# A change to a kernel

A Trainium2 kernel in raw Bass. Each change is traced through the code before it is run; then its result is given, and at the end why.

## The inputs

From the reference program:

~~~python
D_MODEL = 1024
BATCH = 1
SEQ = 256
DEPTH = 1
D_MIX = D_MODEL
ATTN_WIDTH = D_MIX // 2
CONV_WIDTH = D_MIX - ATTN_WIDTH
N_HEADS = 8
HEAD_DIM = ATTN_WIDTH // N_HEADS
CONV_KERNEL = 31
MOBA_BLOCK = 256
MOBA_TOPK = 3
Q_CHUNK = 64
ROPE_THETA = 10000.0
D_FF = -(-8 * D_MODEL // (3 * 256)) * 256
EPS = 1e-6
D_IN = 3 * ATTN_WIDTH + 2 * CONV_WIDTH
DEPTH_2 = 2
CHUNK = 64
Q_BLOCK = 128
N_MIXERS = 2
N_HEADS_2 = 16
HEAD_DIM_2 = 64
D_ATT = N_HEADS_2 * HEAD_DIM_2
SSM_GROUP = 16
D_SSM = D_MODEL
N_GROUPS = D_SSM // SSM_GROUP
STATE = 64
_FF_RAW = -(-8 * D_MODEL // 3)
D_FF_2 = -(-_FF_RAW // 256) * 256
N_FOX = (DEPTH_2 + 1) // 2
N_S5 = DEPTH_2 // 2
DT_MIN = 1e-3
DT_MAX = 1e-1
_drawn_inputs = setup_inputs
def setup_inputs(seed=0):
    out = dict(first_inputs(seed))
    for name, value in second_inputs(seed + 1).items():
        if name != "x":
            out[name + "_2"] = value
    return out
def setup_inputs(seed=0):
    import zlib
    import numpy as np
    out = dict(_drawn_inputs(seed))
    spreads = {}
    factors = {'norm1_g': 3.243,
     'glu_b': 3.31,
     'q_norm_g': 8.0,
     'k_norm_g': 8.0,
     'conv_ln_g': 3.288,
     'conv_ln_b': 3.356,
     'norm2_g': 2.704,
     'fox_q_gain_2': 4.9,
     'fox_k_gain_2': 4.862,
     's5_lam_re_2': 200.0,
     'mix_post_gain_2': 12.055,
     'ffn_pre_gain_2': 7.476,
     'ffn_post_gain_2': 42.208,
     's5_log_dt_2': 54.784,
     's5_lam_im_2': 50.032,
     's5_b_re_2': 64.0,
     's5_b_im_2': 64.0,
     's5_c_re_2': 64.0,
     's5_c_im_2': 64.0}
    for name, (base, spread) in spreads.items():
        noise = np.random.default_rng([zlib.crc32(name.encode()), seed]).standard_normal(out[name].shape)
        drawn = base * np.exp(spread * noise) if base else spread * noise
        out[name] = jnp.asarray(drawn.astype(out[name].dtype))
    for name, factor in factors.items():
        out[name] = (out[name] * factor).astype(out[name].dtype)
    return out
~~~

## The kernel

This version passes the check below. Parts that the changes do not touch are left out, as marked.

~~~python
import math
from contextlib import ExitStack
import numpy as np
import concourse.bass as bass
from concourse import mybir
F32 = mybir.dt.float32
F32R = mybir.dt.float32r
BF16 = mybir.dt.bfloat16
ACT = mybir.ActivationFunctionType
ALU = mybir.AluOpType
AX = mybir.AxisListType
P = 128
TOK = 256
RT = TOK // P
D = 1024
KT = D // P
DFF = 2816
FT = DFF // P
FP = FT // 2
EPS = 1e-6
HD = 64
H1 = 8
H2 = 16
AW = H1 * HD
# ... lines 25 to 32 left out
NBLK = NG // GB
UNIT = 2048
# ... lines 35 to 40 stand in the diff
        self.sems = {}
        self.plan_units()
        self.place()
    KINDS = {
        "nat_ready": (("n1", "ao", "f1", "fp", "fo", "f2", "s", "f3"), 2),
        "transposed": (("n1", "ao", "f1", "fp", "fo", "f2", "s", "f3"), 8),
        "high_ready": (("n1", "ao", "f1", "fp", "fo", "f2", "s", "yg", "f3"), 8),
# ... lines 48 to 57 stand in the diff
        "silu": (("f1", "f2", "f3"), FP), "prod": (("f1", "f2", "f3"), FP),
        "ghigh": (("f1", "f2", "f3"), FP), "glow": (("f1", "f2", "f3"), FP),
# ... lines 60 to 64 left out
    def resolve(self, name):
# ... lines 66 to 70 left out
        if kind in ("transposed", "high_ready", "act_ready"):
            counts["ao"] = KT // 2
        return "all_" + kind, sum(counts[s] for s in stages[:stages.index(stage)])
    def sem(self, name):
        shared, _ = self.resolve(name)
        if shared not in self.sems:
            self.sems[shared] = self.ctx.enter_context(self.nc.semaphore(shared))
        return self.sems[shared]
    def past(self, name, value):
        return self.sem(name), self.resolve(name)[1] + value
    def plan_units(self):
        io = self.io
        self.units = []
        self.first = {}
# ... lines 85 to 123 left out
    def place(self):
# ... lines 125 to 129 left out
        def fixed(name, shape, dt):
            nonlocal cur
            t = at(name, shape, dt, cur)
            self.where[name] = cur
            cur += (int(np.prod(shape[1:])) * (2 if dt == BF16 else 4) + 31) // 32 * 32
            return t
        self.where = {}
        self.x = fixed("x_res", [P, RT, D], F32)
        self.nat = fixed("nat", [P, RT, D], F32)
        self.actH = fixed("actH", [P, KT, TOK], F32R)
        self.actL = fixed("actL", [P, KT, TOK], F32R)
        self.wraw = fixed("wraw", [P, RAW, UNIT], F32)
        self.whi = fixed("whi", [P, RING, UNIT], F32R)
        self.wlo = fixed("wlo", [P, RING, UNIT], F32R)
        self.gb = [fixed(f"postgain{i}", [P, D], F32) for i in range(2)]
        self.ident = fixed("ident", [P, P], F32)
        self.ones = fixed("ones", [P, P], F32)
        self.tri = fixed("tri", [P, P], F32)
        self.swap = fixed("swap", [P, P], F32)
        self.identb = fixed("identb", [P, P], BF16)
        self.maskb = fixed("maskb", [P, P], BF16)
        self.vectors = fixed("vectors", [P, VCOLS + TAPS * 4], F32)
        self.vec, self.taps = self.vectors[:, 0:VCOLS], self.vectors[:, VCOLS:]
        self.mhalf = fixed("mhalf", [P, 16], F32)
# ... lines 154 to 159 stand in the diff
        self.magT = fixed("magT", [P, NG], F32)
        self.qkg = fixed("qkg", [P, 4, HD], F32)
        self.nmax, self.rsum, self.rinv = (fixed(n, [P, RT, H2], F32) for n in ("nmax", "rsum", "rinv"))
        R0 = cur
        class Pen:
            def __init__(s, base, top=end):
                s.cur, s.top = base, top
# ... lines 167 to 204 left out
        self.qn, self.kn = pen("qn", [P, RT, AW]), pen("kn", [P, RT, AW])
# ... lines 206 to 219 left out
        self.gH, self.gL = pen("gH", [P, FT, TOK], F32R), pen("gL", [P, FT, TOK], F32R)
# ... lines 221 to 245 left out
        self.yoH, self.yoL = (at(n, [P, KT, TOK], F32R, R0 + 8192 * i) for i, n in ((2, "yoH"), (3, "yoL")))
# ... lines 247 to 253 left out
        self.ps = ctx.enter_context(nc.psum_tensor("ps", [P, 8, 512], F32))
# ... lines 255 to 259 left out
        self.hi_done, self.lo_done, self.used = s("hi_done"), s("lo_done"), s("unit_used")
    def load_unit(self, sp, n0, view, it=0):
# ... lines 262 to 266 left out
        sp.dma_start(dst, view).then_inc(self.landed[n0 % RAW], 16)
    def split_high(self, act, n0, it=0):
        n = n0 + 4 * it
        act.wait_ge(self.landed[n0 % RAW], 16 * (n0 // RAW + 1) + 16 * it)
        if n0 >= RING:
            act.wait_ge(self.used, n - RING + 1)
        act.activation(self.whi[:, n0 % RING, :], self.wraw[:, n0 % RAW, :], ACT.Copy).then_inc(self.hi_done, 1)
    def split_low(self, dve, n0, it=0):
        n = n0 + 4 * it
        dve.wait_ge(self.hi_done, n + 1)
        dve.tensor_tensor(self.wlo[:, n0 % RING, :], self.wraw[:, n0 % RAW, :],
                          self.whi[:, n0 % RING, :].bitcast(F32), ALU.subtract).then_inc(self.lo_done, 1)
    def mm_features(self, pe, n0, bank, it=0, ready=None, order=range(KT)):
        pe.wait_ge(self.lo_done, n0 + 4 * it + 1)
        s = n0 % RING
        for f in range(2):
            out = self.ps[:, bank, f * TOK:(f + 1) * TOK]
            for i, k in enumerate(order):
                if ready is not None and f == 0:
                    pe.wait_ge(*self.past(ready, i + 1))
# ... lines 287 to 289 left out
                pe.matmul(out, wh, self.actL[:, k, :], start=False, stop=False)
                last = pe.matmul(out, wl, self.actH[:, k, :], start=False, stop=(i == KT - 1))
        last.then_inc(self.used, 1)
    def mm_quarter(self, pe, n0, banks, half, k, ready=None):
        if k == 0:
            pe.wait_ge(self.lo_done, n0 + 1)
        s = n0 % RING
        ka = 4 * half + k
        if ready is not None:
            pe.wait_ge(*self.past(ready, ka + 1))
        wh, wl = self.whi[:, s, k * 512:(k + 1) * 512], self.wlo[:, s, k * 512:(k + 1) * 512]
        for r in range(RT):
            out = self.ps[:, banks[r], :]
            xh, xl = self.actH[:, ka, r * P:(r + 1) * P], self.actL[:, ka, r * P:(r + 1) * P]
            pe.matmul(out, xh, wh, start=(ka == 0), stop=False)
            pe.matmul(out, xh, wl, start=False, stop=False)
            last = pe.matmul(out, xl, wh, start=False, stop=(ka == KT - 1))
        if k == 3:
            last.then_inc(self.used, 1)
# ... lines 309 to 346 stand in the diff
            g = 1.0 if gain is None else self.vec[:, gain + kt:gain + kt + 1]
            act.activation(self.actH[:, kt, :], self.tp_spot(kt, banks), ACT.Copy, scale=g)\
               .then_inc(self.sem(st + "_high_ready"), 1)
    def dve_turn(self, dve, st, banks, n=KT, gain=None):
        for kt in range(n):
            dve.wait_ge(*self.past(st + "_high_ready", kt + 1))
            hi = self.actH[:, kt, :].bitcast(F32)
            if gain is None:
                i = dve.tensor_tensor(self.actL[:, kt, :], self.tp_spot(kt, banks), hi, ALU.subtract)
            else:
# ... lines 357 to 394 stand in the diff
        f = f0 + f_step * it
        if f0 > 0:
            pe.wait_ge(*self.past(st + "_silu", f))
        self.mm_features(pe, n0, a, it, ready)
        if f0 > 0:
            pe.wait_ge(*self.past(st + "_prod", f))
        self.mm_features(pe, n0 + 1, a + 1, it)
    def act_pair(self, act, st, n0, a, f0, it=0, f_step=0):
        f = f0 + f_step * it
        act.wait_ge(self.used, n0 + 4 * it + 1)
# ... lines 405 to 407 left out
        self.split_high(act, n0 + 2, it)
        self.split_high(act, n0 + 3, it)
        act.wait_ge(*self.past(st + "_prod", f + 1))
        dst = self.gH[:, bass.ds(2 * f, 2), :] if f_step else self.gH[:, 2 * f:2 * f + 2, :]
        act.activation(dst, self.prod[:].rearrange("p (a b) -> p a b", a=2), ACT.Copy)\
           .then_inc(self.sem(st + "_ghigh"), 1)
    def dve_pair(self, dve, st, n0, a, f0, it=0, f_step=0):
        f = f0 + f_step * it
        self.split_low(dve, n0 + 2, it)
        dve.wait_ge(self.used, n0 + 4 * it + 2)
# ... lines 418 to 428 left out
    def over_pairs(self, eng, one, prep=None):
        one(0, 0, 0, 0)
        if prep:
            prep(0, 0, 0)
        with eng.Fori(0, (FP - 1) // 2) as it:
            for j in range(2):
                one(2 + 2 * j, 1 + j, it, 2)
                if prep:
                    prep(1 + j, it, 2)
    def pe_ffn(self, pe, st, a, prep=False):
        n = self.first[st + ".up"]
# ... lines 440 to 443 left out
        n = self.first[st + ".down"]
        base = self.ffn_banks(a)[2]
        for i in range(FT // 2):
# ... lines 447 to 453 stand in the diff
        n = self.first[st + ".up"]
        self.over_pairs(act, lambda dn, f0, it, fs: self.act_pair(act, st, n + dn, a, f0, it, fs),
                        (lambda b0, it, bs: self.act_prep(act, a, b0, it, bs)) if prep else None)
        n = self.first[st + ".down"]
        for i in range(FT // 2):
            if n + i + 2 < len(self.units) and i < FT // 2 - 1:
# ... lines 460 to 462 left out
    def dve_ffn(self, dve, st, a):
        n = self.first[st + ".up"]
        self.over_pairs(dve, lambda dn, f0, it, fs: self.dve_pair(dve, st, n + dn, a, f0, it, fs))
        n = self.first[st + ".down"]
        for i in range(FT // 2 - 1):
            if n + i + 2 < len(self.units):
                self.split_low(dve, n + i + 2)
    def pool_prep(self, pool, b0, it=0, step=0):
# ... lines 471 to 487 left out
        pool.tensor_tensor(r, r, t[:, :, 0:T, :], ALU.add).then_inc(done, 1)
# ... lines 489 to 492 left out
        pool.tensor_tensor(o, o, t[:], ALU.add).then_inc(done, 1)
# ... lines 494 to 527 left out
    def pe_attention(self, pe, st, heads, qt, kt, v, p, pt, sb, tb, o_at, between=None):
# ... lines 529 to 548 left out
        def values(h):
# ... lines 550 to 578 left out
    def dve_attention(self, dve, st, heads, pt, nmax, sb, tb, between=None):
# ... lines 580 to 595 left out
    def pe_heads(self, pe, st, src, heads, ready, value, banks, first_fill):
        pe.wait_ge(*self.past(ready, value))
# ... lines 598 to 616 left out
class Chain:
    def __init__(self, eng, sem):
        self.eng, self.sem, self.n = eng, sem, 0
# ... lines 620 to 623 left out
    def wait(self, n=None):
        self.eng.wait_ge(self.sem, self.n if n is None else n)
# ... lines 626 to 635 left out
        c.step(pool.affine_select(out=t, in_=t, compare_op=op, fill=fill, base=base,
                                  pattern=[[step, t.shape[-1]]], channel_multiplier=mult))
# ... lines 638 to 670 left out
Y_ORDER = (0, 2, 4, 6, 1, 3, 5, 7)
# ... lines 672 to 676 left out
def pool_s5_scalars(m, c, pool):
# ... lines 678 to 695 left out
    tt(s["den"], s["den"], s["m1"], ALU.add).then_inc(m.sem("den"), 1)
# ... lines 697 to 770 left out
def build(nc, io, out):
    with ExitStack() as ctx:
        m = Program(nc, ctx, io)
        sem, ps, first = m.sem, m.ps, m.first
# ... lines 775 to 778 left out
        def _(sp):
            for r in range(RT):
                sp.dma_start(m.x[:, r, :], X_IN[r * P:(r + 1) * P, :]).then_inc(sem(f"x_in{r}"), 16)
# ... lines 782 to 793 left out
            starts = {first["f1.up"]: ("f1", io["w_gate"][0], io["w_up"][0]),
                      first["f2.up"]: ("f2", io["ffn_w_gate_2"][0], io["ffn_w_up_2"][0]),
                      first["f3.up"]: ("f3", io["ffn_w_gate_2"][1], io["ffn_w_up_2"][1])}
            while n < len(m.units):
                if n in starts:
                    n = ffn(*starts[n])
                else:
                    m.load_unit(sp, n, m.units[n][0])
# ... lines 802 to 804 left out
                sp.dma_start(out[0, r * P:(r + 1) * P, :], m.x[:, r, :]).then_inc(sem("stored"), 16)
            sp.wait_ge(*m.past("stored", 16 * RT))
# ... lines 807 to 813 stand in the diff
            for i in range(2):
                for r in range(RT):
                    g = m.qkg[:, i, :]
                    c.step(pool.tensor_tensor(m.ropeg[:, i, r, 0, :], m.rope[:, r, 0, :], g, ALU.mult))
                    for h in range(2):
                        a, b = slice(32 * h, 32 * h + 32), slice(32 - 32 * h, 64 - 32 * h)
# ... lines 820 to 828 left out
            def conv(k0, k1):
                acc = m.cacc[:, 2, :]
                for k in range(k0, k1):
                    w = m.taps[:, 4 * k + 2:4 * k + 3].to_broadcast([P, TOK])
                    src, out = m.hpad[:, 2, k:k + TOK], acc if k == 0 else m.ctmp[:]
                    c(pool.tensor_tensor(out, src, w, ALU.mult))
                    if k == 0:
                        c(pool.tensor_tensor(acc, acc, m.vec[:, DWB + 2:DWB + 3].to_broadcast([P, TOK]), ALU.add))
                    elif k < TAPS - 1:
                        c(pool.tensor_tensor(acc, acc, m.ctmp[:], ALU.add))
# ... lines 839 to 853 stand in the diff
                for j in range(2):
# ... lines 855 to 876 stand in the diff
                pool.tensor_tensor(m.V[:, g, :], m.V[:, g, :], m.CT[:, g, :], ALU.mult).then_inc(sem("vc"), 1)
            for j in range(4):
# ... lines 879 to 887 stand in the diff
            pe.wait_ge(*m.past("consts", 1))
            m.pe_turn(pe, "n1", (4, 5, 6, 7))
            for i in range(4):
                m.mm_features(pe, first["u"] + i, i, ready="n1_act_ready" if i == 0 else None)
            for name, banks in (("q", (4, 5)), ("k", (6, 7)), ("v", (0, 1))):
                if name == "v":
                    pe.wait_ge(*m.past("glu", 4))
                for h in range(2):
                    m.mm_half_k(pe, first[name] + h, banks, h)
            m.pe_heads(pe, "a1", m.qn[:].rearrange("p r (h d) -> p r h d", d=HD), (0, H1), "q_ready", 2, (2, 3), 0)
            m.pe_heads(pe, "a1", m.kn[:].rearrange("p r (h d) -> p r h d", d=HD), (0, H1), "k_ready", 2, (2, 3),
# ... lines 899 to 901 left out
            def conv_and_norm(i):
# ... lines 903 to 917 left out
                elif (h, part) == (7, 0):
# ... lines 919 to 921 left out
                            last = pe.matmul(ps[:, 3, r:r + 1], m.csq[:, j, r * P:(r + 1) * P], m.ones[:, 0:1],
                                             start=(j == 0), stop=(j == 3))
# ... lines 924 to 930 stand in the diff
            pe.wait_ge(*m.past("ln_diag", 2))
            pe.matmul(ps[:, 3, 0:TOK], m.ones[:], m.diag[:], start=True, stop=True).then_inc(sem("ln_spread"), 1)
# ... lines 933 to 939 stand in the diff
            pe.wait_ge(*m.past("fp_act_ready", KT))
            pe.wait_ge(*m.past("wf_split", 2))
            for r in range(RT):
                for k in range(KT):
                    xh, xl = m.actH[:, k, r * P:(r + 1) * P], m.actL[:, k, r * P:(r + 1) * P]
                    o = ps[:, 0, H2 * r:H2 * r + H2]
                    pe.matmul(o, xh, m.wfH[:, k, :], start=(k == 0), stop=False)
                    pe.matmul(o, xh, m.wfL[:, k, :], start=False, stop=False)
                    last = pe.matmul(o, xl, m.wfH[:, k, :], start=False, stop=(k == KT - 1))
            last.then_inc(sem("f_done"), 1)
            n = first["fox"]
            for i, banks in enumerate(((4, 5), (6, 7), (4, 5))):
                if i == 2:
                    pe.wait_ge(*m.past("fox_out", 2))
                for h in range(2):
                    m.mm_half_k(pe, n + 2 * i + h, banks, h)
# ... lines 956 to 978 left out
            def others_b(i):
# ... lines 980 to 986 left out
                    pe.wait_ge(*m.past("fox_out", 14))
# ... lines 988 to 997 stand in the diff
            for i in range(4):
                m.mm_features(pe, first["s"] + i, i, ready="s_act_ready" if i == 0 else None)
# ... lines 1000 to 1024 left out
            def swap(j, src, bank, ready, value, done):
                pe.wait_ge(*m.past(ready, value))
# ... lines 1027 to 1050 left out
                last.then_inc(sem("y_turned"), 1)
            for i in range(4):
# ... lines 1053 to 1059 stand in the diff
        def _(act):
            s5 = {k: v[:] for k, v in m.small.items()}
# ... lines 1062 to 1070 stand in the diff
            m.split_high(act, 1)
            act.dma_start(m.qkg[:].rearrange("p a d -> p (a d)"), io["head_gains"].to_broadcast([P, 4 * HD]))\
# ... lines 1073 to 1081 left out
            for j in range(4):
                act.wait_ge(m.used, first["u"] + 3 + j // 2)
# ... lines 1084 to 1088 left out
            def head_squares(st, banks, unit, sq):
                act.wait_ge(m.used, unit)
                for r in range(RT):
                    act.activation(sq[:, r, :], ps[:, banks[r], :], ACT.Square).then_inc(sem(st + "_sq"), 1)
# ... lines 1093 to 1109 left out
            act.wait_ge(*m.past("n1_transposed", KT))
            tap_diagonals(0)
            m.split_high(act, 9)
            act.wait_ge(*m.past("q_head_sums", 1))
# ... lines 1114 to 1116 left out
            for r in range(RT):
                act.wait_ge(m.used, first["v"] + 2)
# ... lines 1119 to 1122 left out
            for h in range(H1):
# ... lines 1124 to 1127 left out
                if h == 5:
                    act.wait_ge(*m.past("ln_centred", 1))
                    act.activation(m.csq[:], m.cacc[:], ACT.Square).then_inc(sem("ln_sq"), 1)
            m.act_turn(act, "ao", (0, 1, 2), n=4)
# ... lines 1132 to 1136 left out
                               bias=m.vec[:, LNB + j:LNB + j + 1]).then_inc(sem("cv_silu"), 1)
            act.wait_ge(*m.past("cv_silu", 4))
# ... lines 1139 to 1145 stand in the diff
            for i in range(2):
                act.wait_ge(*m.past(f"prep_stored{i}", 48 * (NBLK // 2) + 1))
            act.dma_start(m.wf[:], io["fox_w_in_2"][0][:, 4 * D:4 * D + H2].rearrange("(k p) c -> p k c", p=P))\
               .then_inc(sem("wf_in"), 16)
# ... lines 1150 to 1156 stand in the diff
            m.split_high(act, first["fox"] + 1)
            act.wait_ge(*m.past("f_abs", 1))
# ... lines 1159 to 1161 left out
            n = first["fox"]
            def block_out(i, banks):
                act.wait_ge(m.used, n + 2 * i + 2)
                half = i // 3 if i < 6 else i - 6
                for r in range(RT):
                    b = ps[:, banks[r], :]
# ... lines 1168 to 1174 left out
                if i < 6 and i % 3 < 2:
                    blk = i if i < 2 else i - 1
                    if blk > 0:
                        act.wait_ge(*m.past(f"blk{blk - 1}_head_sums", 1))
                    for r in range(RT):
                        act.wait_ge(*m.past("fox_out", 2 * i + r + 1))
                        act.activation(m.sq2[:, r, :].rearrange("p (h d) -> p h d", d=HD),
                                       t[:, r, 8 * half:8 * half + 8, 0:HD], ACT.Square)\
                           .then_inc(sem(f"blk{blk}_sq"), 1)
# ... lines 1184 to 1197 left out
                    m.act_heads(act, "a2", m.qt2, (8, 16), (2, 3), 12)
            m.act_turn(act, "fo", (0, 1, 2, 3))
# ... lines 1200 to 1218 stand in the diff
            def yo_high(i):
                act.wait_ge(*m.past("gated", i + 1))
                act.activation(m.yoH[:, 2 * i:2 * i + 2, :], m.yoT[:, 2 * i:2 * i + 2, :], ACT.Copy)\
                   .then_inc(sem("yo_high"), 1)
            m.split_high(act, n + 1)
            for i in range(4):
                m.split_high(act, n + 2 + i)
                if i % 2 == 0:
                    act.wait_ge(m.used, n + i + 1)
# ... lines 1228 to 1253 left out
            for i, kt in enumerate(Y_ORDER + (None,)):
                if kt is not None:
                    act.wait_ge(*m.past("y_sum", i + 1))
                    act.activation(m.ygT[:, kt, :], m.ygT[:, kt, :], ACT.Gelu_apprx_tanh).then_inc(sem("gelu"), 1)
                if i > 0:
                    act.wait_ge(*m.past("gelu", i))
                    act.activation(m.actH[:, Y_ORDER[i - 1], :], m.ygT[:, Y_ORDER[i - 1], :], ACT.Copy)\
                       .then_inc(sem("yg_high_ready"), 1)
            n = first["glu"]
            for i in range(4):
                m.split_high(act, n + 2 + i)
                act.wait_ge(m.used, n + i + 1)
# ... lines 1266 to 1268 left out
                    yo_high(i - 1)
            yo_high(3)
# ... lines 1271 to 1284 stand in the diff
            s5 = {k: v[:] for k, v in m.small.items()}
            m.dve_scale(dve, "n1")
            m.split_low(dve, 0)
            dve.wait_ge(*m.past("vectors_in", 16))
            m.dve_turn(dve, "n1", (4, 5, 6, 7), gain=N1)
            for i in range(1, 5):
                m.split_low(dve, i)
            for j in range(4):
                dve.wait_ge(*m.past("sig", j + 1))
                dve.scalar_tensor_tensor(m.hpad[:, j, TAPS - 1:], ps[:, j // 2, (j % 2) * TOK:(j % 2 + 1) * TOK],
                                         m.vec[:, GLUB + j:GLUB + j + 1], m.csig[:, j, :], ALU.add, ALU.mult)\
# ... lines 1296 to 1302 left out
            def conv(count):
                for _ in range(min(count, len(taps_left))):
                    k, j = taps_left.pop(0)
                    w = m.taps[:, 4 * k + j:4 * k + j + 1]
                    src = m.hpad[:, j, k:k + TOK]
# ... lines 1308 to 1315 left out
            def head_norms(st, banks, t, ki, unit):
                dve.wait_ge(*m.past(st + "_sq", 2))
                dve.reduce_sum(m.ss[:], m.sq1[:].rearrange("p r (h d) -> p (r h) d", d=HD), AX.X)\
                   .then_inc(sem(st + "_head_sums"), 1)
# ... lines 1320 to 1322 left out
                dve.wait_ge(*m.past(st + "_rstd", 1))
                dve.wait_ge(*m.past("rope_ready", 1))
                hd = lambda a: a.rearrange("p (h d) -> p h d", d=HD)
                for r in range(RT):
                    rs = m.rs[:, 8 * r:8 * r + 8].unsqueeze(2).to_broadcast([P, 8, HD])
# ... lines 1328 to 1336 left out
                    dve.tensor_tensor(t[:, r, :], t[:, r, :], m.rtmp2[:], ALU.add).then_inc(sem(st + "_ready"), 1)
# ... lines 1338 to 1352 left out
            def conv_and_norm(h):
# ... lines 1354 to 1360 left out
                if h == 5:
                    dve.wait_ge(*m.past("ln_sum", 1))
                    dve.scalar_tensor_tensor(m.cacc[:], ps[:, 3:4, 0:TOK].to_broadcast([P, 4, TOK]), -1.0 / AW,
                                             m.cacc[:], ALU.mult, ALU.add).then_inc(sem("ln_centred"), 1)
                if h == 7:
                    dve.wait_ge(*m.past("ln_second", 1))
                    dve.tensor_copy(m.ss[:, 0:2], ps[:, 3, 0:2]).then_inc(sem("ln_head_sums"), 1)
# ... lines 1368 to 1370 left out
            for r in range(RT):
                dve.tensor_tensor(m.nat[:, r, 0:AW].rearrange("p (h d) -> p h d", d=HD),
# ... lines 1373 to 1375 left out
            m.dve_turn(dve, "ao", (0, 1, 2), n=4)
            dve.wait_ge(*m.past("ln_rstd", 1))
            for r in range(RT):
                dve.tensor_scalar(m.diag[:, r * P:(r + 1) * P], m.ident[:], m.rs[:, r:r + 1], None, ALU.mult)\
# ... lines 1380 to 1384 left out
            dve.wait_ge(*m.past("cv_high", 1))
            dve.tensor_tensor(m.actL[:, 4:8, :], m.csq[:], m.actH[:, 4:8, :].bitcast(F32), ALU.subtract)\
# ... lines 1387 to 1405 stand in the diff
            m.dve_turn(dve, "fp", (0, 1, 2, 3), gain=MIXPRE)
            m.split_low(dve, n + 1)
            dve.wait_ge(*m.past("f_done", 1))
            dve.wait_ge(*m.past("fb_in", 16))
            c(dve.tensor_tensor(m.fl[:, 0], ps[:, 0, 0:2 * H2].rearrange("p (r h) -> p r h", r=2),
                                m.fb[:].unsqueeze(1).to_broadcast([P, RT, H2]), ALU.add))
# ... lines 1412 to 1416 left out
            def head_sums(blk):
                st = f"blk{blk}"
                dve.wait_ge(*m.past(st + "_sq", 2))
                dve.reduce_sum(m.ss[:], m.sq2[:].rearrange("p r (h d) -> p (r h) d", d=HD), AX.X)\
                   .then_inc(sem(st + "_head_sums"), 1)
            def head_norm(blk):
                dve.wait_ge(*m.past(f"blk{blk}_rstd", 1))
# ... lines 1424 to 1473 left out
            for r in range(RT):
# ... lines 1475 to 1477 left out
                dve.tensor_tensor(t, t, m.ga[:, r, 512:D], ALU.mult).then_inc(sem("fo_nat_ready"), 1)
# ... lines 1479 to 1492 left out
            for i in range(4):
                m.split_low(dve, n + 2 + i)
                if i % 2 == 1:
                    dve.wait_ge(m.used, n + i + 1)
# ... lines 1497 to 1514 left out
            for j in range(4):
# ... lines 1516 to 1520 left out
                dve.tensor_tensor_scan(flat(m.W[:, grp[j], :]), flat(m.D0[:, grp[j], :]), flat(m.V[:, grp[j], :]), 0.0,
                                       ALU.mult, ALU.add).then_inc(sem("scanned"), 1)
# ... lines 1523 to 1534 left out
            def yg_low(i):
                kt = Y_ORDER[i]
# ... lines 1537 to 1550 left out
            def yo_low(i):
                dve.wait_ge(*m.past("yo_high", i + 1))
                t = slice(2 * i, 2 * i + 2)
                dve.tensor_tensor(m.yoL[:, t, :], m.yoT[:, t, :], m.yoH[:, t, :].bitcast(F32), ALU.subtract)\
                   .then_inc(sem("yo_low"), 1)
# ... lines 1556 to 1612 left out
~~~

## The check

Each version is built for the chip and then run in the instruction-level simulator with its race detector on. The run must end, and the outputs must be finite and agree with the reference within bounds. A version can fail by a data race, a semaphore race, a deadlock, NaN or inf, wrong values, a read of memory that it has not written, or a refusal by the build. The simulator fills memory that was never written with NaN and refuses most reads of bytes that still belong to an earlier tile.

## Change 1, to the kernel above

~~~diff
--- before.py
+++ after.py
@@ -35,6 +35,8 @@
 RAW = 4
 RING = 2
 NEG = -3.0e38
+NORMS = ("n1", "q", "k", "ln", "f1", "fp", "blk0", "blk1", "blk2", "blk3", "pm0", "f2", "pf0", "s", "pm1", "f3", "pf1")
+NORM_COUNTS = {st: 1 if st in ("q", "k", "ln") or st[:3] == "blk" else RT for st in NORMS}
 class Program:
     def __init__(self, nc, ctx, io):
         self.nc, self.ctx, self.io = nc, ctx, io
@@ -48,10 +50,8 @@
         "act_ready": (("n1", "ao", "f1", "fp", "fo", "f2", "s", "yg", "f3"), 8),
         "squares": (("n1", "f1", "fp", "pm0", "f2", "pf0", "s", "pm1", "f3", "pf1"), 2),
         "head_sums": (("q", "k", "ln", "blk0", "blk1", "blk2", "blk3"), 1),
-        "var": (("n1", "q", "k", "ln", "f1", "fp", "blk0", "blk1", "blk2", "blk3", "pm0", "f2", "pf0", "s",
-                 "pm1", "f3", "pf1"), 1),
-        "rstd": (("n1", "q", "k", "ln", "f1", "fp", "blk0", "blk1", "blk2", "blk3", "pm0", "f2", "pf0", "s",
-                  "pm1", "f3", "pf1"), 1),
+        "var": (NORMS, NORM_COUNTS), "rstd": (NORMS, NORM_COUNTS),
+        "first": (("o1", "f1", "o2", "f2", "o3", "f3"), 1),
         "x_ready": (("f1", "fp", "pm0", "pf0", "pm1", "pf1"), 2),
         "normed": (("pm0", "pf0", "pm1", "pf1"), 2),
         "sq": (("q", "k", "blk0", "blk1", "blk2", "blk3"), 2),
@@ -154,6 +154,7 @@
         self.halfpi = fixed("halfpi", [P, 1], F32)
         self.zero1 = fixed("zero1", [P, 1], F32)
         self.ss = fixed("ss", [P, 16], F32)
+        self.rdiag = fixed("rdiag", [P, RT, P], F32)
         self.rs = fixed("rs", [P, 16], F32)
         self.cosT = fixed("cosT", [P, NG], F32)
         self.sinT = fixed("sinT", [P, NG], F32)
@@ -309,38 +310,51 @@
     def mm_half_k(self, pe, n0, banks, half, ready=None):
         for k in range(4):
             self.mm_quarter(pe, n0, banks, half, k, ready)
-    def mm_k_pair(self, pe, n0, base, xh, xl, k0, kn, waits=(), step=1):
+    def mm_k_pair(self, pe, n0, base, xh, xl, k0, kn, waits=(), step=1, first=None):
         pe.wait_ge(self.lo_done, n0 + 1)
         s = n0 % RING
-        for k in range(2):
-            for name, value in waits:
-                pe.wait_ge(*self.past(name, value + step * k))
-            for r in range(RT):
-                h, l = xh[:, k0 + k, r * P:(r + 1) * P], xl[:, k0 + k, r * P:(r + 1) * P]
-                w = [[t[:, s, k * 1024 + c * 512:k * 1024 + (c + 1) * 512] for c in range(2)]
-                     for t in (self.whi, self.wlo)]
-                st, sp_ = k0 + k == 0, k0 + k == kn - 1
-                for c in range(2):
-                    pe.matmul(self.ps[:, base + 2 * r + c, :], h, w[0][c], start=st, stop=False)
-                for c in range(2):
-                    pe.matmul(self.ps[:, base + 2 * r + c, :], h, w[1][c], start=False, stop=False)
-                for c in range(2):
-                    last = pe.matmul(self.ps[:, base + 2 * r + c, :], l, w[0][c], start=False, stop=sp_)
+        order = [(k, r) for k in range(2) for r in range(RT)] if first is None else \
+            [(k, r) for r in range(RT) for k in range(2)]
+        for k, r in order:
+            if r == 0:
+                for name, value in waits:
+                    pe.wait_ge(*self.past(name, value + step * k))
+            h, l = xh[:, k0 + k, r * P:(r + 1) * P], xl[:, k0 + k, r * P:(r + 1) * P]
+            w = [[t[:, s, k * 1024 + c * 512:k * 1024 + (c + 1) * 512] for c in range(2)]
+                 for t in (self.whi, self.wlo)]
+            st, sp_ = k0 + k == 0, k0 + k == kn - 1
+            for c in range(2):
+                pe.matmul(self.ps[:, base + 2 * r + c, :], h, w[0][c], start=st, stop=False)
+            for c in range(2):
+                pe.matmul(self.ps[:, base + 2 * r + c, :], h, w[1][c], start=False, stop=False)
+            for c in range(2):
+                last = pe.matmul(self.ps[:, base + 2 * r + c, :], l, w[0][c], start=False, stop=sp_)
+            if first is not None and (k, r) == (1, 0):
+                last.then_inc(self.sem(first), 1)
         last.then_inc(self.used, 1)
     def tp_spot(self, kt, banks):
         b, h = banks[kt % len(banks)], kt // len(banks)
         return self.ps[:, b, h * TOK:(h + 1) * TOK]
-    def pe_turn(self, pe, st, banks, n=KT, natural_ready=None):
-        tp = self.sem(st + "_transposed")
-        for kt in range(n):
+    def pe_turn(self, pe, st, banks, n=KT, scaled=True):
+        def one(kt, r):
+            out = self.tp_spot(kt, banks)[:, r * P:(r + 1) * P]
+            cols = slice(kt * P, (kt + 1) * P)
+            if scaled:
+                return pe.matmul(out, self.x[:, r, cols], self.rdiag[:, r, :], start=True, stop=True)
+            return pe.transpose(out, self.nat[:, r, cols], self.ident[:])
+        early = len(banks) if scaled else 0
+        for r in range(RT):
+            pe.wait_ge(*self.past(st + "_nat_ready", r + 1))
+            for kt in range(early):
+                last = one(kt, r)
+                if r == RT - 1:
+                    last.then_inc(self.sem(st + "_transposed"), 1)
+        for kt in range(early, n):
             if kt >= len(banks):
                 pe.wait_ge(*self.past(st + "_act_ready", kt - len(banks) + 1))
             for r in range(RT):
-                if kt == 0:
-                    pe.wait_ge(*self.past(st + "_nat_ready", r + 1))
-                last = pe.transpose(self.tp_spot(kt, banks)[:, r * P:(r + 1) * P],
-                                    self.nat[:, r, kt * P:(kt + 1) * P], self.ident[:])
-            last.then_inc(tp, 1)
+                last = one(kt, r)
+            last.then_inc(self.sem(st + "_transposed"), 1)
     def act_turn(self, act, st, banks, n=KT, gain=None):
         for kt in range(n):
             act.wait_ge(*self.past(st + "_transposed", kt + 1))
@@ -357,38 +371,43 @@
                 i = dve.scalar_tensor_tensor(self.actL[:, kt, :], self.tp_spot(kt, banks),
                                              self.vec[:, gain + kt:gain + kt + 1], hi, ALU.mult, ALU.subtract)
             i.then_inc(self.sem(st + "_act_ready"), 1)
-    def act_squares(self, act, st, src, ready=None, values=None):
+    def act_squares(self, act, st, src, r, *ready):
+        act.wait_ge(*ready)
+        act.activation(self.nat[:, r, :], src, ACT.Square, accum_out=self.ss[:, r:r + 1])\
+           .then_inc(self.sem(st + "_squares"), 1)
+    def act_norms(self, act, post, pre, base, first, used):
         for r in range(RT):
-            if ready is not None:
-                act.wait_ge(*self.past(ready, values[r]))
-            act.activation(self.nat[:, r, :], src(r), ACT.Square, accum_out=self.ss[:, r:r + 1])\
-               .then_inc(self.sem(st + "_squares"), 1)
-    def pool_rstd(self, pool, st, n, mean_of, ready, value):
-        pool.wait_ge(*self.past(ready, value))
-        pool.tensor_scalar(self.rs[:, 0:n], self.ss[:, 0:n], 1.0 / mean_of, EPS, ALU.mult, ALU.add)\
-            .then_inc(self.sem(st + "_var"), 1)
-        pool.wait_ge(*self.past(st + "_var", 1))
-        pool.tensor_tensor(self.rs[:, 0:n], self.rs[:, 0:n], self.mhalf[:, 0:n], ALU.pow)\
-            .then_inc(self.sem(st + "_rstd"), 1)
+            ready = self.past(first, 1) if r == 0 else (self.used, used)
+            self.act_squares(act, post, self.acc_row(base, r), r, *ready)
+        if pre:
+            for r in range(RT):
+                self.act_squares(act, pre, self.x[:, r, :], r, *self.past(post + "_x_ready", r + 1))
+    def pool_rstd(self, pool, st, mean_of, ready, cols=None):
+        for i, c in enumerate((slice(0, 1), slice(1, 2)) if cols is None else (slice(0, cols),)):
+            rs = self.rs[:, c]
+            pool.wait_ge(*self.past(ready, i + 1))
+            pool.tensor_scalar(rs, self.ss[:, c], 1.0 / mean_of, EPS, ALU.mult, ALU.add)\
+                .then_inc(self.sem(st + "_var"), 1)
+            pool.wait_ge(*self.past(st + "_var", i + 1))
+            pool.tensor_tensor(rs, rs, self.mhalf[:, c], ALU.pow).then_inc(self.sem(st + "_rstd"), 1)
     def dve_scale(self, dve, st):
-        dve.wait_ge(*self.past(st + "_rstd", 1))
         for r in range(RT):
-            dve.tensor_scalar(self.nat[:, r, :], self.x[:, r, :], self.rs[:, r:r + 1], None, ALU.mult)\
+            dve.wait_ge(*self.past(st + "_rstd", r + 1))
+            dve.tensor_scalar(self.rdiag[:, r, :], self.ident[:], self.rs[:, r:r + 1], None, ALU.mult)\
                .then_inc(self.sem(st + "_nat_ready"), 1)
     def acc_row(self, base, r):
         return self.ps[:, base + 2 * r:base + 2 * r + 2, :]
     def dve_postnorm(self, dve, st, base, gain, gain_ready, gain_value):
-        dve.wait_ge(*self.past(st + "_rstd", 1))
         dve.wait_ge(*self.past(gain_ready, gain_value))
         g = gain[:].rearrange("p (a b) -> p a b", a=2)
         for r in range(RT):
+            dve.wait_ge(*self.past(st + "_squares", r + 1))
             t = self.nat[:, r, :].rearrange("p (a b) -> p a b", a=2)
-            dve.scalar_tensor_tensor(t, self.acc_row(base, r), self.rs[:, r:r + 1], g, ALU.mult, ALU.mult)\
-               .then_inc(self.sem(st + "_normed"), 1)
-        for r in range(RT):
+            dve.tensor_tensor(t, self.acc_row(base, r), g, ALU.mult).then_inc(self.sem(st + "_normed"), 1)
             dve.wait_ge(*self.past(st + "_normed", r + 1))
-            dve.tensor_tensor(self.x[:, r, :], self.x[:, r, :], self.nat[:, r, :], ALU.add)\
-               .then_inc(self.sem(st + "_x_ready"), 1)
+            dve.wait_ge(*self.past(st + "_rstd", r + 1))
+            dve.scalar_tensor_tensor(self.x[:, r, :], self.nat[:, r, :], self.rs[:, r:r + 1], self.x[:, r, :],
+                                     ALU.mult, ALU.add).then_inc(self.sem(st + "_x_ready"), 1)
     def ffn_banks(self, a):
         return a, a + 1, (4 if a == 0 else 0)
     def pe_pair(self, pe, st, n0, a, f0, it=0, f_step=0, ready=None):
@@ -447,7 +466,8 @@
             if i == 0:
                 pe.wait_ge(*self.past(act_ready, KT))
             pe.wait_ge(*self.past(st + "_glow", i + 1))
-            self.mm_k_pair(pe, n + i, base, self.gH, self.gL, 2 * i, FT)
+            self.mm_k_pair(pe, n + i, base, self.gH, self.gL, 2 * i, FT,
+                           first=st + "_first" if i == FT // 2 - 1 else None)
             if prep and i % 2 == 1:
                 self.pe_prep(pe, a, FP + i // 2)
     def act_ffn(self, act, st, a, prep=False):
@@ -807,7 +827,7 @@
         @block.gpsimd
         def _(pool):
             c = pool_constants(m, pool)
-            m.pool_rstd(pool, "n1", 2, D, "n1_squares", 2)
+            m.pool_rstd(pool, "n1", D, "n1_squares")
             pool.wait_ge(*m.past("qk_in", 16 * 2))
             for i in (0, 2):
                 c(pool.tensor_scalar(m.qkg[:, i, :], m.qkg[:, i, :], HD ** -0.5, None, ALU.mult))
@@ -839,15 +859,15 @@
                     else:
                         pool.tensor_tensor(acc, acc, m.ctmp[:], ALU.add).then_inc(sem("conv_pool"), 1)
             conv(0, 5)
-            m.pool_rstd(pool, "q", 16, HD, "q_head_sums", 1)
+            m.pool_rstd(pool, "q", HD, "q_head_sums", 16)
             conv(5, 7)
-            m.pool_rstd(pool, "k", 16, HD, "k_head_sums", 1)
+            m.pool_rstd(pool, "k", HD, "k_head_sums", 16)
             conv(7, TAPS)
             pool_s5_growth(m, c, pool)
-            m.pool_rstd(pool, "ln", 2, AW, "ln_head_sums", 1)
+            m.pool_rstd(pool, "ln", AW, "ln_head_sums", 2)
             pool_s5_inputs(m, c, pool)
             pool_s5_powers(m, c, pool)
-            m.pool_rstd(pool, "f1", 2, D, "f1_squares", 2)
+            m.pool_rstd(pool, "f1", D, "f1_squares")
             pool.wait_ge(*m.past("c_in", 16))
             m.pool_prep(pool, 0)
             with pool.Fori(0, (FP - 1) // 2) as it:
@@ -855,22 +875,22 @@
                     m.pool_prep(pool, 1 + j, it, 2)
             for b in range(FP, NBLK):
                 m.pool_prep(pool, b)
-            m.pool_rstd(pool, "fp", 2, D, "fp_squares", 2)
+            m.pool_rstd(pool, "fp", D, "fp_squares")
             for r in range(RT):
                 c.step(pool.memset(m.qa[:, r, :, HD:HD + 1], 1.0))
                 c.step(pool.memset(m.ka[:, r, :, HD + 1:HD + 2], 1.0))
             for i, (t, g) in enumerate(((m.ka, 3), (m.qa, 2), (m.ka, 3), (m.qa, 2))):
-                m.pool_rstd(pool, f"blk{i}", 16, HD, f"blk{i}_head_sums", 1)
+                m.pool_rstd(pool, f"blk{i}", HD, f"blk{i}_head_sums", 16)
                 for r in range(RT):
                     pool.wait_ge(*m.past("head_normed", 2 * i + r + 1))
                     v = t[:, r, 8 * (i // 2):8 * (i // 2) + 8, 0:HD]
                     pool.tensor_tensor(v, v, m.qkg[:, g:g + 1, :].to_broadcast([P, 8, HD]), ALU.mult)\
                         .then_inc(sem("gained"), 1)
-            m.pool_rstd(pool, "pm0", 2, D, "pm0_squares", 2)
-            m.pool_rstd(pool, "f2", 2, D, "f2_squares", 2)
+            m.pool_rstd(pool, "pm0", D, "pm0_squares")
+            m.pool_rstd(pool, "f2", D, "f2_squares")
             pool_s5_phases(m, c, pool)
-            m.pool_rstd(pool, "pf0", 2, D, "pf0_squares", 2)
-            m.pool_rstd(pool, "s", 2, D, "s_squares", 2)
+            m.pool_rstd(pool, "pf0", D, "pf0_squares")
+            m.pool_rstd(pool, "s", D, "s_squares")
             for j in range(4):
                 pool.wait_ge(*m.past("vs_done", j + 1))
                 g = slice(16 * j, 16 * j + 16)
@@ -879,9 +899,9 @@
                 pool.wait_ge(*m.past("zs_done", j + 1))
                 g = slice(16 * j, 16 * j + 16)
                 pool.tensor_tensor(m.W[:, g, :], m.W[:, g, :], m.CT[:, g, :], ALU.mult).then_inc(sem("zc"), 1)
-            m.pool_rstd(pool, "pm1", 2, D, "pm1_squares", 2)
-            m.pool_rstd(pool, "f3", 2, D, "f3_squares", 2)
-            m.pool_rstd(pool, "pf1", 2, D, "pf1_squares", 2)
+            m.pool_rstd(pool, "pm1", D, "pm1_squares")
+            m.pool_rstd(pool, "f3", D, "f3_squares")
+            m.pool_rstd(pool, "pf1", D, "pf1_squares")
         @block.tensor
         def _(pe):
             idn = m.ident
@@ -924,7 +944,7 @@
                     last.then_inc(sem("ln_second"), 1)
             m.pe_attention(pe, "a1", (0, H1), m.qt, m.kt1, m.vn, m.p1, m.pt1, (4, 5), (6, 7),
                            lambda r, h: ps[:, r, h * HD:(h + 1) * HD], conv_and_norm)
-            m.pe_turn(pe, "ao", (0, 1, 2), n=4)
+            m.pe_turn(pe, "ao", (0, 1, 2), n=4, scaled=False)
             n = first["o1"]
             ao = (("ao_act_ready", 1),)
             m.mm_k_pair(pe, n, 4, m.actH, m.actL, 0, KT, ao)
@@ -933,7 +953,7 @@
             m.mm_k_pair(pe, n + 1, 4, m.actH, m.actL, 2, KT, (("ao_act_ready", 3),))
             pe.wait_ge(*m.past("cv_act_ready", 1))
             m.mm_k_pair(pe, n + 2, 4, m.actH, m.actL, 4, KT)
-            m.mm_k_pair(pe, n + 3, 4, m.actH, m.actL, 6, KT)
+            m.mm_k_pair(pe, n + 3, 4, m.actH, m.actL, 6, KT, first="o1_first")
             m.pe_turn(pe, "f1", (0, 1, 2, 3))
             m.pe_ffn(pe, "f1", 4, prep=True)
             m.pe_turn(pe, "fp", (0, 1, 2, 3))
@@ -988,10 +1008,10 @@
                 m.mm_quarter(pe, n + 12 + i // 4, (4, 5), i // 4 % 2, i % 4)
             m.pe_attention(pe, "a2", (8, 16), m.qt2, m.kt2, m.va, m.p2, m.pt2, (0, 1), (2, 3),
                            lambda r, h: ps[:, 6 + r, (h - 8) * HD:(h - 7) * HD], others_b)
-            m.pe_turn(pe, "fo", (0, 1, 2, 3))
+            m.pe_turn(pe, "fo", (0, 1, 2, 3), scaled=False)
             for i in range(4):
                 m.mm_k_pair(pe, first["o2"] + i, 4, m.actH, m.actL, 2 * i, KT,
-                            (("fo_act_ready", 2 * i + 1),))
+                            (("fo_act_ready", 2 * i + 1),), first="o2_first" if i == 3 else None)
             m.pe_turn(pe, "f2", (0, 1, 2, 3))
             m.pe_ffn(pe, "f2", 4)
             m.pe_turn(pe, "s", (4, 5, 6, 7))
@@ -1053,7 +1073,8 @@
                 m.mm_features(pe, first["glu"] + i, i, ready="yg_act_ready" if i == 0 else None,
                               order=Y_ORDER)
             for i in range(4):
-                m.mm_k_pair(pe, first["o3"] + i, 4, m.yoH, m.yoL, 2 * i, KT, (("yo_low", i + 1),), step=0)
+                m.mm_k_pair(pe, first["o3"] + i, 4, m.yoH, m.yoL, 2 * i, KT, (("yo_low", i + 1),), step=0,
+                            first="o3_first" if i == 3 else None)
             m.pe_turn(pe, "f3", (0, 1, 2, 3))
             m.pe_ffn(pe, "f3", 4)
         @block.scalar
@@ -1062,9 +1083,7 @@
             for t, name in ((m.vectors, "vectors"), (m.lamdt, "lamdt")):
                 act.dma_start(t[:], io[name]).then_inc(sem(name + "_in"), 16)
             for r in range(RT):
-                act.wait_ge(*m.past(f"x_in{r}", 16))
-                act.activation(m.nat[:, r, :], m.x[:, r, :], ACT.Square, accum_out=m.ss[:, r:r + 1])\
-                   .then_inc(sem("n1_squares"), 1)
+                m.act_squares(act, "n1", m.x[:, r, :], r, *m.past(f"x_in{r}", 16))
             m.split_high(act, 0)
             act.wait_ge(*m.past("vectors_in", 16))
             m.act_turn(act, "n1", (4, 5, 6, 7), gain=N1)
@@ -1139,7 +1158,8 @@
             act.activation(m.actH[:, 4:8, :], m.csq[:], ACT.Copy).then_inc(sem("cv_high"), 1)
             m.split_high(act, 13)
             m.split_high(act, 14)
-            m.act_squares(act, "f1", lambda r: m.x[:, r, :], "f1_x_ready", (1, 2))
+            for r in range(RT):
+                m.act_squares(act, "f1", m.x[:, r, :], r, *m.past("f1_x_ready", r + 1))
             m.act_turn(act, "f1", (0, 1, 2, 3), gain=N2)
             m.split_high(act, 15)
             m.act_ffn(act, "f1", 4, prep=True)
@@ -1150,7 +1170,8 @@
             act.dma_start(m.fb[:], io["fox_b_f_2"].to_broadcast([P, H2])).then_inc(sem("fb_in"), 16)
             act.dma_start(m.gb[0][:], io["mix_post_gain_2"][0:1, :].to_broadcast([P, D])).then_inc(sem("gain0_in"), 16)
             act.dma_start(m.gb[1][:], io["ffn_post_gain_2"][0:1, :].to_broadcast([P, D])).then_inc(sem("gain1_in"), 16)
-            m.act_squares(act, "fp", lambda r: m.x[:, r, :], "fp_x_ready", (1, 2))
+            for r in range(RT):
+                m.act_squares(act, "fp", m.x[:, r, :], r, *m.past("fp_x_ready", r + 1))
             act.wait_ge(*m.past("wf_in", 16))
             act.activation(m.wfH[:], m.wf[:], ACT.Copy).then_inc(sem("wf_high"), 1)
             m.act_turn(act, "fp", (0, 1, 2, 3), gain=MIXPRE)
@@ -1200,19 +1221,15 @@
             n = first["o2"]
             for i in range(3):
                 m.split_high(act, n + 2 + i)
-            act.wait_ge(m.used, n + 4)
-            m.act_squares(act, "pm0", lambda r: m.acc_row(4, r))
-            m.act_squares(act, "f2", lambda r: m.x[:, r, :], "pm0_x_ready", (1, 2))
+            m.act_norms(act, "pm0", "f2", 4, "o2_first", n + 4)
             act.dma_start(m.gb[0][:], io["mix_post_gain_2"][1:2, :].to_broadcast([P, D])).then_inc(sem("gain0_in"), 16)
             m.act_turn(act, "f2", (0, 1, 2, 3), gain=FFNPRE)
             m.split_high(act, n + 5)
             m.act_ffn(act, "f2", 4)
             n = first["s"]
-            act.wait_ge(m.used, n)
-            m.act_squares(act, "pf0", lambda r: m.acc_row(0, r))
+            m.act_norms(act, "pf0", "s", 0, "f2_first", n)
             act.dma_start(m.RTab[:], m.Rd).then_inc(sem("r_in"), 16)
             act.dma_start(m.OTab[:], m.Od).then_inc(sem("o_in"), 16)
-            m.act_squares(act, "s", lambda r: m.x[:, r, :], "pf0_x_ready", (1, 2))
             act.wait_ge(*m.past("pf0_normed", 2))
             act.dma_start(m.gb[1][:], io["ffn_post_gain_2"][1:2, :].to_broadcast([P, D])).then_inc(sem("gain1_in"), 16)
             m.act_turn(act, "s", (4, 5, 6, 7), gain=MIXPRE + 8)
@@ -1271,14 +1288,11 @@
             n = first["o3"]
             for i in range(1, 4):
                 m.split_high(act, n + 1 + i)
-            act.wait_ge(m.used, n + 4)
-            m.act_squares(act, "pm1", lambda r: m.acc_row(4, r))
-            m.act_squares(act, "f3", lambda r: m.x[:, r, :], "pm1_x_ready", (1, 2))
+            m.act_norms(act, "pm1", "f3", 4, "o3_first", n + 4)
             m.act_turn(act, "f3", (0, 1, 2, 3), gain=FFNPRE + 8)
             m.split_high(act, n + 5)
             m.act_ffn(act, "f3", 4)
-            act.wait_ge(m.used, len(m.units))
-            m.act_squares(act, "pf1", lambda r: m.acc_row(0, r))
+            m.act_norms(act, "pf1", None, 0, "f3_first", len(m.units))
         @block.vector
         def _(dve):
             c = Chain(dve, sem("dve_chain"))
@@ -1387,19 +1401,18 @@
                .then_inc(sem("cv_act_ready"), 1)
             m.split_low(dve, 13)
             m.split_low(dve, 14)
-            def residual(st, base):
+            def residual(st, base, first, used):
                 for r in range(RT):
+                    dve.wait_ge(*(m.past(first, 1) if r == 0 else (m.used, used)))
                     xr = m.x[:, r, :].rearrange("p (a b) -> p a b", a=2)
                     dve.tensor_tensor(xr, xr, m.acc_row(base, r), ALU.add).then_inc(sem(st + "_x_ready"), 1)
-            dve.wait_ge(m.used, first["o1"] + 4)
-            residual("f1", 4)
+            residual("f1", 4, "o1_first", m.first["o1"] + 4)
             m.dve_scale(dve, "f1")
             m.dve_turn(dve, "f1", (0, 1, 2, 3), gain=N2)
             m.split_low(dve, 15)
             m.dve_ffn(dve, "f1", 4)
             n = first["fox"]
-            dve.wait_ge(m.used, n)
-            residual("fp", 0)
+            residual("fp", 0, "f1_first", n)
             dve.wait_ge(*m.past("wf_high", 1))
             dve.tensor_tensor(m.wfL[:], m.wf[:], m.wfH[:].bitcast(F32), ALU.subtract).then_inc(sem("wf_split"), 2)
             m.dve_scale(dve, "fp")
~~~

### Trace

**Step 1. Hunks in order.**
- Module: `NORMS`, `NORM_COUNTS` (1 for q, k, ln, blk*; otherwise 2).
- `KINDS`: `var` and `rstd` take that dict; new kind `first` with six stages.
- `place`: new `rdiag` [P, 2, 128] F32, 1024 bytes per partition, so later addresses shift.
- `mm_k_pair`: with `first`, row-outer order and an extra increment after row 0.
- `pe_turn`: scaled form multiplies `x` by `rdiag`, with the first `len(banks)` tiles done row by row; unscaled form keeps `nat`.
- `act_squares`, `act_norms`, `pool_rstd`, `dve_scale`, `dve_postnorm`: per-row waits on `ss`, `rs`, `nat`, `x`.
- `pe_ffn`: `first` on unit i = 10.
- Pool calls: new arguments, same order.
- PE calls: `scaled=False` for ao and fo; `first` for o1, o2, o3.
- ACT: new calls; the RTab and OTab DMAs move after the s squares.
- DVE: `residual` waits per row.

**Step 2. Do the dict counts resolve and match pool order?** `resolve` ends with `sum(counts[s] for s in stages[:stages.index(stage)])`, and `counts["ao"] = KT // 2` shows `counts` is keyed by stage. How a dict given in `KINDS` becomes `counts` lies in lines 66 to 70, left out. With the intended meaning, the bases for `rstd` are n1 0, q 2, k 3, ln 4, f1 5, fp 7, blk0 9, blk1 10, blk2 11, blk3 12, pm0 13, f2 15, pf0 17, s 19, pm1 21, f3 23, pf1 25, ending at 27. Pool calls come in exactly that order. A call with `cols=None` loops twice, one with 16 or 2 once, so increments are 2 and 1. The printed head waits use value 1, which agrees.

**Step 3. `mm_k_pair` with `first`.** For o1 the last unit has k0 = 6, kn = 8. The order is (0,0), (1,0), (0,1), (1,1). Tuple (1,0) is k = 7 on row 0: it stops banks 4 and 5 and increments `first`. Row 1 then uses banks 6 and 7, and its last matmul increments `used`. No matmul gets both increments. `st` is false throughout, since k0 is not 0. Input waits run at r == 0: o2 waits fo_act_ready 7, then 8, before any row 1 work; o3 waits yo_low 4 twice. For the FFN, k0 = 20 and kn = 22 behave the same in banks 0 to 3. The Trainium skill says matmuls complete in program order, so `first` means row 0 is final. Shared values are o1 1, f1 2, o2 3, f2 4, o3 5, f3 6, matching PE order.

**Step 4. Could ACT, DVE and PE meet in one PSUM bank?** ACT reads row 0 (for pm0, banks 4 and 5) while PE writes 6 and 7. For row 1 ACT waits `used`, n + 4, that is the whole last unit. DVE waits `st + "_squares", r + 1` before `tensor_tensor(t, self.acc_row(base, r), g, ...)`, so it reads 4 and 5 while ACT is on 6 and 7. In `residual`, row 0 waits `first` and row 1 waits `used`. No bank is shared at any time.

**Step 5. Early turn banks.** PE now writes all four banks' row 0 halves after only `nat_ready` 1. The tight place is fp: its turn uses banks 0 to 3, the same as the f1 down sums. DVE issues residual row 0, residual row 1 (reading banks 2 and 3), then `dve_scale` row 0. The skill gives VectorE as strict FIFO. More directly, Pool's second rstd plays no part, but `nat_ready` 1 comes from a later DVE instruction than both reads, so banks 2 and 3 are free. The f1, f2 and f3 turns use 0 to 3 while sums sit in 4 to 7; s uses 4 to 7 while pf0 sits in 0 to 3. n1 finds 4 to 7 unused.

**Step 6. Turn counts.** Scaled: row 0 for kt 0 to 3 without increments, row 1 for kt 0 to 3 with one each, then kt 4 waits act_ready 1 and kt 7 waits act_ready 4. The total is 8. ACT reads bank 0 after transposed 1 while PE fills bank 1. kt 4 reuses bank 0 only after DVE finished kt 0. `start=True, stop=True` clears bits and not data, so the row 0 half survives. Unscaled ao has early = 0: both nat_ready waits come first, then four increments, matching count 4.

**Step 7. Is the product right and legal?** matmul gives `x[:, r, cols].T @ rdiag[:, r, :]`, so out[feature, token] = x[token, feature] · rs[token]. Both operands are F32 in SBUF, 128 by 128, output fp32 within one bank. Off-diagonal zeros are harmless with finite x. It replaces the old scaled `nat` transpose exactly in meaning.

**Step 8. Who writes the new reads first?** `rdiag[r]` is written by DVE before nat_ready r + 1. `ident` is now read by DVE at n1, earlier than before. Pool runs `pool_constants` before `pool_rstd(pool, "n1", ...)`, and DVE waits n1_rstd. The visible constants use `c.step`; the rest of the helper is left out. `x` for n1 comes by x_in, ACT squares, Pool, DVE, then PE: a transitive chain.

**Step 9. Reuse of rdiag and x.** DVE overwrites `rdiag` for f1 only after f1_rstd, which follows f1_x_ready, which follows o1_first, raised by PE after its n1 turn. Residual and postnorm writes to `x` also follow a later PE increment. The same holds for fp, f2, s, f3.

**Step 10. ss and rs, row by row.** After pm0, ACT writes ss[0] for f2 only after pm0_x_ready 1, which DVE raises after pm0_rstd 1, when Pool has read ss[0]. Column 1 needs pm0_x_ready 2. Pool rewrites rs[0] for f2 after f2_squares 1, hence after DVE's `scalar_tensor_tensor` used it; rs[1] likewise after f2_squares 2. Each pow waits for its own var, i + 1.

**Step 11. nat.** ACT's junk square into nat[r] precedes DVE's product because DVE waits squares r + 1. The f2 square overwrites nat[r] after pm0_x_ready r + 1, when DVE has consumed it. At f1, the ao transposes lie before o1_first on PE. The sum is x + (acc·g)·rs, equal apart from rounding. The product has one PSUM input, the update none.

**Step 12. Moved DMAs.** RTab and OTab now start after ACT waits pf0_x_ready 2. Starting later cannot clash with the old region holder. A hang would need an engine whose work leads to that value to wait for r_in or o_in first. The old code issued them after the pf0 squares, so `pool_s5_phases`, whose body is left out, is the place to doubt; nothing printed shows such a wait. gb[1] is still refilled after pf0_normed 2, and gb[0] after pm0_x_ready 2.

**Step 13. Names and space.** `residual`'s parameter `first` shadows the table only inside it, and the call uses `m.first["o1"]`. `rdiag` adds 1 KiB; `end` and the pens are left out, so no total can be formed.

**Step 14. Weighing.** No fault follows from the printed lines. Remaining doubts are the dict handling in `resolve`, 1 KiB of space, and the moved DMAs. The riskiest new access is PE's early write of banks 2 and 3 in the fp turn, closed by DVE issuing both `residual` rows before `dve_scale` row 0. The forecast is a pass.

Verdict before the run: it passes the check (chance of passing: 84 in 100).

### Result

The version passed the check.

## Why change 1 passed

A near version failed with a data race:

~~~text
RaceCondition: Single-core race (core 0)
WRITE(RTab_157) without proper synchronization with prior op READ(gH_139) which is PE instruction #4179, but this WRITE is only synchronized with PE instructions through #4175. The current op is SDMA packets on HWDGE queue of Activation (qActDynamicHW) engines 0,1,2,3,4,5,6,7,8,9,10,11,12,13,14,15 (#59 on engine 0).
Prior Instruction I-4135 :  PE Matmult out=[dt.float32@ps_set+512:[[4096, 128], [1, 512]]] in=[dt.float32r@wlo_55_set+2560:[[4096, 128], [1, 512]], dt.float32r@gH_139_set+5120:[[5632, 128], [1, 128]]] start_tensor_calc=False stop_tensor_calc=False tile_size=(128, 128) tile_position=(0, 0) 
[cut]
~~~

From that version to this one:

~~~diff
--- before.py
+++ after.py
@@ -1228,7 +1228,7 @@
             m.act_ffn(act, "f2", 4)
             n = first["s"]
+            m.act_norms(act, "pf0", "s", 0, "f2_first", n)
             act.dma_start(m.RTab[:], m.Rd).then_inc(sem("r_in"), 16)
             act.dma_start(m.OTab[:], m.Od).then_inc(sem("o_in"), 16)
-            m.act_norms(act, "pf0", "s", 0, "f2_first", n)
             act.wait_ge(*m.past("pf0_normed", 2))
             act.dma_start(m.gb[1][:], io["ffn_post_gain_2"][1:2, :].to_broadcast([P, D])).then_inc(sem("gain1_in"), 16)
~~~

The place that could most easily have broken is the pair of DMAs into `m.RTab` and `m.OTab` on the ACT queue. The message shows that the RTab write conflicts with an earlier read of `gH`, so the two share bytes. The down-projection matmuls of f2 read `gH` through the last unit.

In the passing version `m.act_norms(act, "pf0", "s", 0, "f2_first", n)` comes first. For row 1 it waits `(self.used, used)` with n = `first["s"]`, which PE reaches only after the last f2 matmul. The s squares then wait for `pf0_x_ready` up to 2. The Trainium skill's DMA page says a DMA's semaphore wait happens on the issuing sequencer before dispatch, so the DMAs inherit that order.

The near version issues the DMAs before `act_norms`. Its RTab write is ordered only through PE #4175, but the read is PE #4179. The operands fit the last down unit: gH offset 5120 = 20 · 256, hence k = 20, row 0; wlo offset 2560 = 2048 + 512, hence slot 1, second 512 columns of k0; output bank 1. The deciding rule, from the message, is that a write into reused bytes must be ordered after the last read. Whether OTab also overlaps live data is not shown. Behaviour on a chip: not run.

The trace in hindsight. The forecast was right. Step 12 reached the decisive place but closed it loosely: "Starting later cannot clash with the old region holder" compares with the older order and names neither `gH` nor the `used` wait inside `act_norms`. Step 14 ranked the fp turn's early bank writes as riskiest, while the near run failed at the moved DMAs. Its other chains recount correctly: `rstd` ends at 27, `first` runs 1 to 6.

The pass settles, for the simulator, the doubts about dict counts in `resolve`, the 1 KiB of space and a hang from the later DMAs. Step 2 rested on left-out lines of `resolve`, step 8 on those of `pool_constants`, step 12 on the unseen body of `pool_s5_phases`, and step 13 on `end` and the pens.

To carry over. When a wait is moved into a helper, check each DMA issued near the helper call: if its destination reuses bytes that PE still reads, it must be issued after the wait that covers PE's last read, not only after some earlier progress of PE.
